# A change to a kernel

A Trainium2 kernel in Tile for eight cores. Each change is traced through the code before it is run; then its result is given, and at the end why.

## The inputs

From the reference program:

~~~python
D_MODEL = 1024
BATCH = 1
SEQ = 4096
DEPTH = 1
CHUNK = 64
MEM_LEN = 256
D_MIX = D_MODEL
HEAD_DIM = 64
SSM_WIDTH = D_MIX // 2
SSM_HEADS = SSM_WIDTH // HEAD_DIM
SSM_GROUPS = 2
SSM_STATE = 128
CONV_WIDTH = 4
CONV_DIM = SSM_WIDTH + 2 * SSM_GROUPS * SSM_STATE
SSM_IN = CONV_DIM + SSM_WIDTH + SSM_HEADS
RWKV_WIDTH = D_MIX // 4
RWKV_HEADS = RWKV_WIDTH // HEAD_DIM
DECAY_LORA = 64
AAA_LORA = 64
RWKV_IN = 4 * RWKV_WIDTH + DECAY_LORA + AAA_LORA
XATTN_WIDTH = D_MIX - SSM_WIDTH - RWKV_WIDTH
XATTN_HEADS = XATTN_WIDTH // HEAD_DIM
XATTN_IN = 2 * XATTN_WIDTH
IN_WIDTH = SSM_IN + RWKV_IN + XATTN_IN
NORM_EPS = 1e-6
LNX_EPS = 64e-5
L2_EPS = 1e-12
kernel_name = "hymba_ssd_rwkv7_memxattn_trunk"
_first_inputs = setup_float32
_narrow_inputs = setup_float32
~~~

The reference program's inputs, by name, type and shape, before any split over the cores:

~~~text
x: bfloat16 [1, 4096, 1024]
mem: bfloat16 [1, 256, 1024]
mem_norm_w: bfloat16 [1024]
w_mem_kv: bfloat16 [1024, 512]
pre_norm_w: bfloat16 [1, 1024]
w_in: bfloat16 [1, 1024, 3208]
conv_w: bfloat16 [1, 4, 1024]
conv_b: bfloat16 [1, 1024]
dt_bias: bfloat16 [1, 8]
a_log: bfloat16 [1, 8]
d_skip: bfloat16 [1, 8]
ssm_norm_w: bfloat16 [1, 512]
shift_mu: bfloat16 [1, 1152]
w0: bfloat16 [1, 256]
w2: bfloat16 [1, 64, 256]
a0: bfloat16 [1, 256]
a2: bfloat16 [1, 64, 256]
k_k: bfloat16 [1, 256]
k_a: bfloat16 [1, 256]
r_k: bfloat16 [1, 4, 64]
lnx_w: bfloat16 [1, 256]
lnx_b: bfloat16 [1, 256]
w_out: bfloat16 [1, 1024, 1024]
post_norm_w: bfloat16 [1, 1024]
~~~

## The kernel

This version passes the check below. Parts that the changes do not touch are left out, as marked.

~~~python
import numpy as np
import concourse.bass as bass
import concourse.tile as tile
from concourse import mybir
from concourse.libnrt import CoreAddress, get_dma_mask_from_physical, logical_to_physical_core_id
F32 = mybir.dt.float32
BF = mybir.dt.bfloat16
AF = mybir.ActivationFunctionType
OP = mybir.AluOpType
AX = mybir.AxisListType
T = 512
NT = 4
D = 1024
KC = 8
CX, CB, CC, CZ, CDT = 0, 512, 768, 1024, 1536
CR = 1544
CK, CV, CG, CL = CR + 256, CR + 512, CR + 768, CR + 1024
CQ = CR + 1152
CXG = CQ + 256
IN_W = 3208
GROUPS = [list(range(8))]
def input_shard_spec():
    return {}
def kernel(tc, ins, outs):
    nc = tc.nc
    V, S, G, PE, SP = nc.vector, nc.scalar, nc.gpsimd, nc.tensor, nc.sync
# ... lines 27 to 31 left out
    eye = np.eye(128, dtype=np.float32)
    si = np.arange(128)[:, None]
    ti = np.arange(128)[None, :]
    SU = (si < ti).astype(np.float32)
    U = (si <= ti).astype(np.float32)
    SL = (si > ti).astype(np.float32)
# ... lines 38 to 43 left out
    for p in range(8):
        for i in range(8):
            for j in range(8):
                tab[p, :, i * 8 + j] = 1.0 if i < j < p else 0.0
            tab[p, :, 64 + i] = 0.0 if i < p else -1e30
        tab[p, :, 72] = 1.0 if p > 0 else 0.0
    tab_d = nc.inline_tensor(tab, name="k_tab")
    class Meter:
        def __init__(self, eng, fixed, rate):
            self.eng, self.fixed, self.rate, self.t = eng, fixed, rate, 0.0
        def __getattr__(self, name):
            fn = getattr(self.eng, name)
            def call(*a, **k):
                o = k.get("out", a[0] if a else None)
                try:
                    n = 1
                    for d in o.shape[1:]:
                        n *= d
                    self.t += self.fixed + n * self.rate
                except (AttributeError, TypeError):
                    pass
                return fn(*a, **k)
            return call
    V = Meter(nc.vector, 65.0, 0.8)
    S = Meter(nc.scalar, 90.0, 0.85)
    def evac(dst, src, scale=None):
        lag = V.t - S.t
        if abs(lag) > 3000:
            V.t = S.t = 0.0
            V.t = 3000.0 if lag > 0 else 0.0
            S.t = 3000.0 if lag < 0 else 0.0
        if S.t <= V.t:
            S.activation(dst, src, AF.Copy)
        else:
            V.tensor_copy(out=dst, in_=src)
    from contextlib import ExitStack
    with ExitStack() as es:
        cp = es.enter_context(tc.sbuf_pool(name="const", bufs=1))
        wp = es.enter_context(tc.sbuf_pool(name="work", bufs=2))
        pp = es.enter_context(tc.psum_pool(name="ps", bufs=6))
        tp = es.enter_context(tc.psum_pool(name="tp", bufs=2))
        def ps():
            return pp.tile([128, 512], F32, name="ps", tag="ps")
        def tps():
            return tp.tile([128, 1024], BF, name="tps", tag="tps")
        def b1024(name):
            return wp.tile([128, D], BF, name=name, tag="b1024", bufs=5)
        def b512(name):
            return wp.tile([128, 512], BF, name=name, tag="b512", bufs=5)
        def f512(name):
            return wp.tile([128, 512], F32, name=name, tag="f512", bufs=2)
        x2 = x[0]
        def load_x(i):
            t = b1024("xrow")
            SP.dma_start(out=t[:], in_=x2[bass.ds(pid * 512 + i * 128, 128), :])
            return t
        cb = cp.tile([128, 8 * 128], BF, name="cb")
        pn = cp.tile([8, 128], BF, name="pn")
        xh = b1024("xh")
        tabt = cp.tile([128, 80], F32, name="tabt")
        cft = cp.tile([128, 256], F32, name="cft")
        xrows = [load_x(i) for i in range(NT)]
        S.dma_start(out=cb[:], in_=cbf_d[:, :])
        S.dma_start(out=pn[:], in_=ins["pre_norm_w"][0].rearrange("(n p) -> n p", p=128))
        S.preload_act_table_set("natural_log_exp_and_others")
        SP.dma_start(out=xh[0:3, :], in_=x2[bass.ds((pid * 512 + 4093) % 4096, 3), :])
        SP.dma_start(out=tabt[:], in_=tab_d[bass.ds(pid, 1), :, :].rearrange("a p f -> (a p) f"))
        ident = cb[:, 0:128]
        mask4 = cb[:, 128:384].unsqueeze(1).to_broadcast([128, 2, 256])
        sl4 = cb[:, 384:512].unsqueeze(1).to_broadcast([128, 4, 128])
        bdm = cb[:, 512:640]
        neg4 = cb[:, 640:768].unsqueeze(1).to_broadcast([128, 4, 128])
        hident = cb[:, 768:896]
        cmat = cb[:, 896:1024]
        triu = cft[:, 0:128]
        ones32 = cft[:, 128:256]
        prow = cp.tile([128, 128], BF, name="prow")
        V.memset(prow[:], 0.0)
        r0 = 0
        PR = {}
        def prow_load(names):
            nonlocal r0
            for nm, n in names:
                fl = ins[nm][:]
                while len(fl.shape) > 1:
                    fl = fl.flatten_outer_dims() if len(fl.shape) > 2 else fl.rearrange("a b -> (a b)")
                S.dma_start(out=prow[r0:r0 + n, :], in_=fl.rearrange("(n p) -> n p", p=128))
                PR[nm] = r0
                r0 += n
        prow_load([("shift_mu", 9), ("k_k", 2), ("k_a", 2), ("w0", 2), ("a0", 2), ("r_k", 2), ("conv_w", 32),
                   ("conv_b", 8), ("lnx_b", 2), ("ssm_norm_w", 4), ("mem_norm_w", 8)])
        win = ins["w_in"][0].rearrange("(c p) n -> p c n", p=128)
        wR = cp.tile([128, KC, CL - CDT], BF, name="wR", tag="W1")
        w3 = cp.tile([128, KC, 1152], BF, name="w3", tag="W3")
        wC = cp.tile([128, KC, 1024], BF, name="wC", tag="sC")
        wkv = cp.tile([128, KC, 512], BF, name="wkv", tag="sK")
        SP.dma_start(out=wR[:, :, 0:CV - CDT], in_=win[:, :, CDT:CV])
        SP.dma_start(out=w3[:, :, 0:640], in_=win[:, :, CL:IN_W])
        def bcast_row(name, n, src, eng):
            t = cp.tile([128, n], BF, name=name)
            eng.dma_start(out=t[:], in_=src.partition_broadcast(128))
            return t
        def vec(nm):
            fl = ins[nm]
            return fl[0] if len(fl.shape) == 2 else fl[:]
        w2p = cp.tile([128, 256], BF, name="w2p")
        a2p = cp.tile([128, 256], BF, name="a2p")
        G.memset(w2p[:], 0.0)
        G.memset(a2p[:], 0.0)
        SP.dma_start(out=w2p[0:64, :], in_=ins["w2"][0])
        SP.dma_start(out=a2p[64:128, :], in_=ins["a2"][0])
# ... lines 155 to 161 left out
        for i in range(2):
            mrow = cp.tile([128, D], BF, name=f"mrow{i}", tag=f"mq{i}")
# ... lines 164 to 169 left out
        postw = bcast_row("postw", 1024, vec("post_norm_w"), SP)
        def wcol(c, col, n=128):
            if col >= CL:
                return w3[:, c, col - CL:col - CL + n]
            if col >= CDT:
                return wR[:, c, col - CDT:col - CDT + n]
            if col >= CZ:
                return w3[:, c, 640 + col - CZ:640 + col - CZ + n]
            return wC[:, c, col:col + n]
        dp = cp.tile([128, 64], F32, name="dp")
        V.memset(dp[:, 40:41], 1e-6)
        V.memset(dp[:, 43:44], 1.0)
        EPS, ONE = dp[:, 40:41], dp[:, 43:44]
        def rsqrt_act(dst, src, scale, bias):
            t = wp.tile([128, 16], F32, name="rsq_t", tag="rsq_t")
            n, np_ = src.shape[-1], src.shape[0]
            S.activation(t[0:np_, 0:n], src, AF.Ln, bias=bias, scale=scale)
            S.activation(dst, t[0:np_, 0:n], AF.Exp, scale=-0.5)
        I32 = mybir.dt.int32
        def rsqrt_dve(dst, src, scale, bias):
            n = src.shape[-1]
            t = wp.tile([128, 64], F32, name="nwt", tag="nwt", bufs=3)
            v, y, w = t[:, 0:n], t[:, 16:16 + n], t[:, 32:32 + n]
            V.tensor_scalar(v, src, scale, bias, OP.mult, OP.add)
            V.tensor_scalar(w.bitcast(I32), v.bitcast(I32), 1, None, OP.arith_shift_right)
            V.tensor_scalar(y.bitcast(I32), w.bitcast(I32), -1, 0x5F3759DF, OP.mult, OP.add)
            for k in range(2):
                V.scalar_tensor_tensor(w, y, -0.5, y, OP.mult, OP.mult)
                V.tensor_tensor(w, w, v, OP.mult)
                V.scalar_tensor_tensor(dst if k == 1 else y, w, 1.5, y, OP.add, OP.mult)
        HO = 4
        hT = cp.tile([128, KC, HO + T], BF, name="hT", tag="sH")
        junk = cp.tile([128, D], BF, name="junk")
        def norm_T(src, npart, pw, dst, mask=None, dve=False):
            ss = wp.tile([128, 1], F32, name="ss", tag="ss")
            S.activation(junk[0:npart, :], src, AF.Square, accum_out=ss[0:npart, :])
            rs = wp.tile([128, 1], F32, name="rs", tag="rs")
            if dve:
                rsqrt_dve(rs[:], ss[:], 1.0 / D, 1e-6)
            else:
                rsqrt_act(rs[0:npart, :], ss[0:npart, :], 1.0 / D, EPS[0:npart, :])
            if mask is not None:
                V.tensor_tensor(rs[0:npart, :], rs[0:npart, :], mask[0:npart, :], OP.mult)
            xs = wp.tile([128, D], BF, name="xs", tag="xs", bufs=2)
            V.tensor_scalar(xs[0:npart, :], src, rs[0:npart, :], None, OP.mult)
            t = tps()
            for c in range(KC):
                PE.transpose(t[:, c * 128:c * 128 + npart], xs[0:npart, c * 128:(c + 1) * 128], ident[0:npart, 0:npart])
            V.tensor_tensor(dst, t[:].rearrange("p (c q) -> p c q", c=KC)[:, :, 0:npart],
                            pw.unsqueeze(2).to_broadcast([128, KC, npart]), OP.mult)
        ptp = tps()
        PE.transpose(ptp[:, 0:8], pn[:], ident[0:8, 0:8])
        prn = cp.tile([128, 8], F32, name="prn")
        V.tensor_copy(out=prn[:], in_=ptp[:, 0:8])
        for i in range(NT):
            norm_T(xrows[i][:], 128, prn[:], hT[:, :, HO + i * 128:HO + (i + 1) * 128])
        norm_T(xh[0:3, :], 3, prn[:], hT[:, :, 1:4], mask=tabt[:, 72:73])
        ptp = tps()
        PE.transpose(ptp[:, 0:128], prow[:], ident)
        par = cp.tile([128, 128], F32, name="par")
        V.tensor_copy(out=par[:], in_=ptp[:, 0:128])
        def P1(nm, i):
            return par[:, PR[nm] + i:PR[nm] + i + 1]
        def PN(nm, a, b):
            return par[:, PR[nm] + a:PR[nm] + b]
        mu2 = cp.tile([128, 9, 2], F32, name="mu2")
        V.tensor_scalar(mu2[:, :, 0], PN("shift_mu", 0, 9), -1.0, 1.0, OP.mult, OP.add)
        V.tensor_copy(out=mu2[:, :, 1], in_=PN("shift_mu", 0, 9))
        V.tensor_scalar(dp[:, 9:11], PN("k_k", 0, 2), -1.0, None, OP.mult)
        V.tensor_scalar(dp[:, 11:13], PN("k_a", 0, 2), 0.5, None, OP.mult)
        V.tensor_scalar(dp[:, 13:15], PN("k_a", 0, 2), -0.5, 1.0, OP.mult, OP.add)
        V.tensor_scalar(dp[:, 15:17], PN("w0", 0, 2), 0.5, None, OP.mult)
        V.tensor_scalar(dp[:, 17:19], PN("a0", 0, 2), 0.5, None, OP.mult)
        V.tensor_scalar(dp[:, 19:27], PN("conv_b", 0, 8), 0.5, None, OP.mult)
        V.tensor_scalar(dp[:, 27:29], PN("lnx_b", 0, 2), 0.5, None, OP.mult)
        def proj(col):
            p = ps()
            for c in range(KC):
                PE.matmul(p[:], lhsT=wcol(c, col), rhs=hT[:, c, HO:HO + T], start=(c == 0), stop=(c == KC - 1))
            return p
        rt = {"r0": (CR, 0), "r1": (CR + 128, 1), "k0": (CK, 2), "k1": (CK + 128, 3), "v0": (CV, 4),
              "v1": (CV + 128, 5), "g0": (CG, 6), "g1": (CG + 128, 7), "lat": (CL, 8)}
        hal = tp.tile([128, 512], F32, name="hal", tag="tps")
        halr, halc = hal[:, 0:64], hal[:, 64:128]
        halcs = cp.tile([128, 8, 4], BF, name="halcs")
        def rP(nm):
            col, f = rt[nm]
            p = proj(col)
            h = halr[:, f * 4:f * 4 + 3]
            for c in range(KC):
                PE.matmul(h, lhsT=wcol(c, col), rhs=hT[:, c, 1:4], start=(c == 0), stop=(c == KC - 1))
            A1 = b512("A1")
            A2 = wp.tile([128, 2 + T], BF, name="A2", tag="Ur", bufs=3)
            S.activation(A1[:], p[:], AF.Copy, scale=mu2[:, f, 0:1])
            S.activation(A2[:, 2:2 + T], p[:], AF.Copy, scale=mu2[:, f, 1:2])
            V.tensor_scalar(A2[:, 1:2], halr[:, f * 4 + 2:f * 4 + 3], mu2[:, f, 1:2], None, OP.mult)
            return A1, A2
        def rS(st, dst, eng=None):
            A1, A2 = st
            (eng or V).tensor_tensor(dst[:], A1[:], A2[:, 1:1 + T], OP.add)
            return dst
        KE = cp.tile([128, 4, T], BF, name="KE", tag="sY")
        NE = cp.tile([128, 4, T], BF, name="NE", tag="sE")
        kk = [KE[:, 0, :], KE[:, 1, :]]
        kb = [KE[:, 2, :], KE[:, 3, :]]
        sm = cp.tile([128, 16, 32], F32, name="sm")
        u_, au, e1, l1, dt_, dA, acs, eacs, dte, nacs, tot, a8 = [sm[:, k, :] for k in range(12)]
        etot = sm[:, 12, :]
        dAh = cp.tile([128, 2, 32], BF, name="dAh")
        def b8(t8):
            return t8.unsqueeze(1).to_broadcast([128, 4, 8])
        def v48(t):
            return t.rearrange("p (i h) -> p i h", i=4)
        def dt_mm():
            dtp = ps()
            for i in range(NT):
                for c in range(KC):
                    PE.matmul(dtp[:, i * 8:(i + 1) * 8], lhsT=hT[:, c, HO + i * 128:HO + (i + 1) * 128],
                              rhs=wcol(c, CDT, 8), start=(c == 0), stop=(c == KC - 1))
            V.tensor_tensor(v48(u_), v48(dtp[:, 0:32]), b8(dtb[:]), OP.add)
            V.scalar_tensor_tensor(au, u_, -1.0, u_, OP.mult, OP.min)
# ... lines 291 to 293 left out
            S.activation(a8[:, 0:8], alog[:], AF.Exp)
            V.tensor_scalar(a8[:, 0:8], a8[:, 0:8], -1.0, None, OP.mult)
            V.tensor_tensor(v48(dA), v48(dt_), b8(a8[:, 0:8]), OP.mult)
            V.tensor_copy(out=dAh[:, 0, :], in_=dA)
            V.tensor_tensor(dAh[:, 1, :], dA, dAh[:, 0, :], OP.subtract)
            V.tensor_tensor(dA, dAh[:, 0, :], dAh[:, 1, :], OP.add)
        def dt_cum():
            acp = ps()
            PE.matmul(acp[:, 0:32], lhsT=triu, rhs=dA, start=True, stop=True)
            PE.matmul(acp[:, 32:64], lhsT=ones32, rhs=dA, start=True, stop=True)
            V.tensor_copy(out=acs, in_=acp[:, 0:32])
            V.tensor_scalar(nacs, acp[:, 0:32], -1.0, None, OP.mult)
            V.tensor_copy(out=tot, in_=acp[:, 32:64])
            S.activation(eacs, acs, AF.Exp)
            V.tensor_tensor(dte, tot, acs, OP.subtract)
            S.activation(dte, dte, AF.Exp)
            V.tensor_tensor(dte, dte, dt_, OP.mult)
            S.activation(etot, tot, AF.Exp)
        def k_shift(f, st):
            rS(st, KE[:, 2 + f])
            sq = b512("sq")
            S.activation(sq[:], kb[f], AF.Square, scale=dp[:, 9 + f:10 + f])
            return sq
        def k_norm(f, sq):
            n2 = ps()
            PE.matmul(n2[:], lhsT=bdm, rhs=sq[:], start=True, stop=True)
            ln = f512("lnk")
            V.tensor_scalar(ln[:], n2[:], 1e-18, None, OP.max)
            S.activation(ln[:], ln[:], AF.Ln)
            ri = b512("rik")
            S.activation(ri[:], ln[:], AF.Exp, scale=-0.5)
            V.scalar_tensor_tensor(kk[f], kb[f], dp[:, 9 + f:10 + f], ri[:], OP.mult, OP.mult)
        stk0 = rP("k0")
        stk1 = rP("k1")
        sq0 = k_shift(0, stk0)
        stl = rP("lat")
        sq1 = k_shift(1, stk1)
        k_norm(0, sq0)
        dt_mm()
        str0 = rP("r0")
        k_norm(1, sq1)
        dt_cum()
        tl = cp.tile([128, T], BF, name="tl", tag="tl")
        rS(stl, tl)
        S.activation(tl[0:64, :], tl[0:64, :], AF.Tanh)
        rst = cp.tile([128, T], BF, name="rst", tag="rst")
        G.memset(rst[:], 1.0)
        G.memset(rst[:].rearrange("p (i t) -> p i t", i=NT)[:, :, 0:1], 0.0)
        EM = float(-np.exp(-0.5) * 0.5)
        Dc, km, BT, KT = [], [], [], []
        epall = cp.tile([128, 2, NT, 130], BF, name="epall", tag="ep")
        Epos = [epall[:, 0], epall[:, 1]]
        bon = cp.tile([128, 16], F32, name="bon")
        AZ = cp.tile([128, 2, NT, 2, 2, 128], BF, name="AZ")
# ... lines 348 to 350 left out
        HP = [slice(0, 64), slice(64, 128)]
        def decay(f):
            wps = ps()
            PE.matmul(wps[:], lhsT=w2p[:, f * 128:(f + 1) * 128], rhs=tl[:], start=True, stop=True)
            aps = ps()
            PE.matmul(aps[:], lhsT=a2p[:, f * 128:(f + 1) * 128], rhs=tl[:], start=True, stop=True)
            th = f512("thw")
            S.activation(th[:], wps[:], AF.Tanh, bias=dp[:, 15 + f:16 + f], scale=0.5)
            V.tensor_scalar(th[:], th[:], EM, EM, OP.mult, OP.add)
            pc = f512("pc")
            V.tensor_tensor_scan(pc[:], rst[:], th[:], 0.0, OP.mult, OP.add)
            tha = b512("tha")
            S.activation(tha[:], aps[:], AF.Tanh, bias=dp[:, 17 + f:18 + f], scale=0.5)
            en = NE[:, f, :]
            S.activation(en, pc[:], AF.Exp, scale=-1.0)
# ... lines 366 to 368 left out
            dc = cp.tile([128, NT], F32, name=f"dc{f}")
# ... lines 370 to 373 left out
            kmf = b512("kmf")
            V.tensor_scalar(kmf[:], tha[:], dp[:, 11 + f:12 + f], dp[:, 13 + f:14 + f], OP.mult, OP.add)
            bt = cp.tile([128, T], BF, name=f"bt{f}", tag=f"bt{f}")
            V.tensor_tensor(bt[:], ana[:], kk[f], OP.mult)
# ... lines 378 to 381 left out
            kmo = cp.tile([128, T], BF, name=f"km{f}", tag=f"km{f}")
            V.tensor_tensor(kmo[:], kmf[:], kb[f], OP.mult)
            km.append(kmo)
            kt = cp.tile([128, T], BF, name=f"kt{f}", tag=f"kt{f}")
            V.tensor_tensor(kt[:], kmo[:], en, OP.mult)
            BT.append(bt); KT.append(kt)
        def r_fin(f, st):
            rb = NE[:, 2 + f, :]
            rS(st, rb)
            for h in range(2):
                (V if h else G).tensor_tensor(AZ[HP[h], f, :, h, 1, :], rb[HP[h], :].rearrange("p (i t) -> p i t", i=NT),
                                              Epos[f][HP[h], :, 2:130], OP.mult)
            pr = b512("prod")
            V.scalar_tensor_tensor(pr[:], rb, P1("r_k", f), km[f][:], OP.mult, OP.mult)
            return pr
        def bonus(f, pr):
            pb = ps()
            for i in range(NT):
                for h in range(2):
                    PE.matmul(pb[:, i * 2 + h:i * 2 + h + 1], lhsT=pr[:, i * 128:(i + 1) * 128],
                              rhs=bdm[:, h * 64:h * 64 + 1], start=True, stop=True)
            V.tensor_scalar(bon[:].rearrange("p (i f h) -> p i f h", i=NT, f=2)[:, :, f, :],
                            pb[:, 0:8].rearrange("p (i h) -> p i h", i=NT), 0.5, None, OP.mult)
        vT = cp.tile([128, 2, T], BF, name="vT", tag="sV")
        def v_fin(f, st):
            rS(st, vT[:, f])
        def gate(p, dst):
            th = b512("thg")
            S.activation(th[:], p[:], AF.Tanh, scale=0.5)
            V.scalar_tensor_tensor(dst, th[:], 1.0, p[:], OP.add, OP.mult)
        rg = cp.tile([128, 2, T], BF, name="rg")
        str1 = rP("r1")
        decay(0)
        stv0 = rP("v0")
        decay(1)
        pr0 = r_fin(0, str0)
        stv1 = rP("v1")
        pr1 = r_fin(1, str1)
        v_fin(0, stv0)
        bonus(0, pr0)
        bonus(1, pr1)
        v_fin(1, stv1)
        for n in range(8):
            for c in range(KC):
                PE.matmul(halc[:, n * 4:n * 4 + 3], lhsT=wcol(c, n * 128), rhs=hT[:, c, 1:4], start=(c == 0), stop=(c == KC - 1))
        V.tensor_copy(out=halcs[:, :, 0:3], in_=halc[:, 0:32].rearrange("p (n k) -> p n k", n=8)[:, :, 0:3])
        yloc = cp.tile([128, NT, 256], BF, name="yloc")
        vtok = cp.tile([128, NT, 256], BF, name="vtok")
        QT = cp.tile([128, NT, 2, 128], BF, name="QT")
        QGt = cp.tile([128, NT, 2, 128], BF, name="QGt", tag="ep")
        GX = cp.tile([128, NT + 1, 2, 256], BF, name="GX")
        G.memset(GX[:, 0, :, 128:256], 0.0)
        for f in range(2):
            G.tensor_copy(out=GX[:, 0, f, 0:128], in_=ident)
        def zv(ap, f, h):
            return ap.rearrange("p (f k h d) -> p f k h d", f=2, k=2, h=2)[:, f, :, h, :]
        def unit(i):
            sl = slice(i * 128, (i + 1) * 128)
            t = tps()
            for f in range(2):
                PE.transpose(t[:, f * 128:(f + 1) * 128], BT[f][:, sl], ident)
                PE.transpose(t[:, 256 + f * 128:256 + (f + 1) * 128], KT[f][:, sl], ident)
                PE.transpose(t[:, 512 + f * 128:512 + (f + 1) * 128], vT[:, f, sl], ident)
            tk = wp.tile([128, 512], BF, name="tk", tag="tk", bufs=2)
            evac(tk[:], t[:, 0:512])
            V.tensor_copy(out=vtok[:, i, :], in_=t[:, 512:768])
            pv = ps()
            for f in range(2):
                PE.matmul(pv[:, f * 128:(f + 1) * 128], lhsT=vT[:, f, sl], rhs=cmat, start=True, stop=True)
            vc = wp.tile([128, 256], BF, name="vc", tag="vc", bufs=2)
            evac(vc[:], pv[:, 0:256])
# ... lines 453 to 455 left out
            for f in range(2):
                arz = AZ[:, f, i].rearrange("p h a t -> p (h a t)")
                p1 = ps()
                PE.matmul(p1[:], lhsT=BT[f][:, sl], rhs=arz, start=True, stop=True)
                m1 = wp.tile([128, 512], BF, name="m1", tag="m1", bufs=4)
                V.tensor_tensor(m1[:].rearrange("p (h q) -> p h q", h=2), p1[:].rearrange("p (h q) -> p h q", h=2), mask4, OP.mult)
                for h in range(2):
                    PE.matmul(p3[:, (f * 2 + h) * 128:(f * 2 + h + 1) * 128], lhsT=AZ[:, f, i, h, 0, :], rhs=BT[f][:, sl],
                              start=True, stop=True)
                p2 = ps()
                PE.matmul(p2[:], lhsT=KT[f][:, sl], rhs=arz, start=True, stop=True)
                m2 = wp.tile([128, 512], BF, name="m2", tag="m2", bufs=4)
                V.tensor_tensor(m2[:].rearrange("p (h q) -> p h q", h=2), p2[:].rearrange("p (h q) -> p h q", h=2), mask4, OP.mult)
                m1s.append(m1); m2s.append(m2)
                yield
            M = wp.tile([128, 4, 128], BF, name="Mc", tag="Mc", bufs=4)
            V.tensor_tensor(M[:], p3[:].rearrange("p (u t) -> p u t", u=4), sl4, OP.mult)
            MT = [m1s[u // 2][:, (u % 2) * 256:(u % 2) * 256 + 128] for u in range(4)]
            z = ps()
            for f in range(2):
                for h in range(2):
                    zf = zv(z[:], f, h)
                    PE.matmul(zf[:, 0, :], lhsT=AZ[:, f, i, h, 0, :], rhs=ident[:, h * 64:(h + 1) * 64], start=True, stop=True)
                    PE.matmul(zf[:, 1, :], lhsT=m2s[f][:, h * 256:h * 256 + 128],
                              rhs=vc[:, f * 128 + h * 64:f * 128 + (h + 1) * 64], start=True, stop=True)
            zb = wp.tile([128, 512], BF, name="zb", tag="zb", bufs=4)
            evac(zb[:], z[:])
            yield
            for lev in range(7):
                if lev < 6:
                    pmt = ps()
                    for u in range(4):
                        PE.matmul(pmt[:, u * 128:(u + 1) * 128], lhsT=M[:, u, :], rhs=MT[u], start=True, stop=True)
                    if lev < 5:
                        pm = ps()
                        for u in range(4):
                            PE.matmul(pm[:, u * 128:(u + 1) * 128], lhsT=MT[u], rhs=M[:, u, :], start=True, stop=True)
                z = ps()
                on_act = S.t < V.t - 2500
                if on_act:
                    PE.matmul(z[:], lhsT=ident, rhs=zb[:], start=True, stop=False)
                for u in range(4):
                    PE.matmul(zv(z[:], u // 2, u % 2), lhsT=MT[u], rhs=zv(zb[:], u // 2, u % 2), start=not on_act,
                              stop=(u == 3 or not on_act))
                zo = zb
                zb = wp.tile([128, 512], BF, name="zb", tag="zb", bufs=4)
                if on_act:
                    S.activation(zb[:], z[:], AF.Copy)
                else:
                    V.tensor_tensor(zb[:], z[:], zo[:], OP.add)
                if lev < 6:
                    MT2 = wp.tile([128, 4, 128], BF, name="MTc", tag="MTc", bufs=4)
                    evac(MT2[:].rearrange("p u t -> p (u t)"), pmt[:])
                    if lev < 5:
                        M2 = wp.tile([128, 4, 128], BF, name="Mc", tag="Mc", bufs=4)
                        evac(M2[:].rearrange("p u t -> p (u t)"), pm[:])
                        M = M2
                    MT = [MT2[:, u, :] for u in range(4)]
                yield
            W = [zb[:, f * 256:f * 256 + 128] for f in range(2)]
            U_ = [zb[:, f * 256 + 128:f * 256 + 256] for f in range(2)]
            pg = ps()
            for f in range(2):
                o = f * 256
                PE.matmul(pg[:, o:o + 128], lhsT=ident, rhs=ident, start=(f == 0), stop=False)
                PE.matmul(pg[:, o:o + 128], lhsT=W[f], rhs=tk[:, f * 128:(f + 1) * 128], start=False, stop=False)
                PE.matmul(pg[:, o + 128:o + 256], lhsT=tk[:, f * 128:(f + 1) * 128], rhs=U_[f], start=False, stop=False)
                PE.matmul(pg[:, o + 128:o + 256], lhsT=tk[:, 256 + f * 128:256 + (f + 1) * 128], rhs=vc[:, f * 128:(f + 1) * 128],
                          start=False, stop=(f == 1))
            gh = wp.tile([128, 4, 128], BF, name="gh", tag="gh", bufs=2)
            V.tensor_tensor(gh[:], pg[:].rearrange("p (g t) -> p g t", g=4), bdm.unsqueeze(1).to_broadcast([128, 4, 128]), OP.mult)
            pq = ps()
            for f in range(2):
                for h in range(2):
                    PE.matmul(pq[:, (f * 2 + h) * 128:(f * 2 + h + 1) * 128], lhsT=W[f], rhs=m1s[f][:, h * 256 + 128:h * 256 + 256],
                              start=True, stop=True)
            for h in range(2):
                V.tensor_tensor(QT[HP[h], i, :, :], pq[HP[h], :].rearrange("p (f h t) -> p f h t", f=2, h=2)[:, :, h, :],
# ... lines 534 to 536 left out
            for f in range(2):
                o = f * 256
                PE.matmul(pc_[:, o:o + 256], lhsT=gh[:, f * 2, :], rhs=GX[:, i, f, :], start=(f == 0), stop=False)
                PE.matmul(pc_[:, o + 128:o + 256], lhsT=ident, rhs=gh[:, f * 2 + 1, :], start=False, stop=(f == 1))
            for f in range(2):
                S.activation(GX[:, i + 1, f, :], pc_[:, f * 256:(f + 1) * 256], AF.Copy, scale=Dc[f][:, i:i + 1])
            py_ = ps()
            first = True
            for f in range(2):
                for h in range(2):
                    o = f * 128 + h * 64
                    PE.matmul(py_[:, o:o + 64], lhsT=m1s[f][:, h * 256 + 128:h * 256 + 256], rhs=U_[f][:, h * 64:(h + 1) * 64],
                              start=first, stop=False)
                    first = False
                    PE.matmul(py_[:, o:o + 64], lhsT=m2s[f][:, h * 256 + 128:h * 256 + 256],
                              rhs=vc[:, o:o + 64], start=False, stop=(f == 1 and h == 1))
            evac(yloc[:, i, :], py_[:, 0:256])
            yield
        cv = cp.tile([128, 8, T], BF, name="cv", tag="cv")
        xs2 = cp.tile([128, 2, NT, 512], BF, name="xs2", tag="sK")
        xtok, Sst = xs2[:, 0], xs2[:, 1]
        btok = cp.tile([128, NT, 256], BF, name="btok")
        dskb = cp.tile([128, 8, 64], BF, name="dskb", tag="tl")
        sx = cp.tile([128, 528], BF, name="sx", tag="rst")
        def hb8(t, i):
            return t[:, i * 8:(i + 1) * 8].unsqueeze(2).to_broadcast([128, 8, 64])
        def v88(a):
            return a.rearrange("p (h d) -> p h d", h=8)
        gath = {}
        def cP(f):
            p = proj(f * 128)
            Uc = wp.tile([128, HO + T], BF, name="Uc", tag="Uc", bufs=2)
            evac(Uc[:, HO:HO + T], p[:])
            G.tensor_copy(out=Uc[:, 1:4], in_=halcs[:, f, 0:3])
            dcv = wp.tile([128, 4, 128], BF, name="dcv", tag="dcv", bufs=2)
            cw = par[:, PR["conv_w"]:PR["conv_w"] + 32].rearrange("p (j f) -> p j f", j=4)[:, :, f]
            G.tensor_tensor(dcv[:], hident.unsqueeze(1).to_broadcast([128, 4, 128]), cw.unsqueeze(2).to_broadcast([128, 4, 128]), OP.mult)
            return Uc, dcv
        def cS(f, st):
            Uc, dcv = st
            q = ps()
            r = PR["conv_b"] + f
            PE.matmul(q[:], lhsT=prow[:], rhs=hident[:, r:r + 1].to_broadcast([128, 512]), start=True, stop=False)
            for j in range(4):
                PE.matmul(q[:], lhsT=dcv[:, j, :], rhs=Uc[:, 1 + j:1 + j + T], start=False, stop=(j == 3))
            th = b512("thc")
            S.activation(th[:], q[:], AF.Tanh)
            V.scalar_tensor_tensor(cv[:, f, :], th[:], 1.0, q[:], OP.add, OP.mult)
        def ssm_conv():
            order = [4, 5, 0, 1, 2, 3, 6, 7]
            st = cP(order[0])
            yield
            for n in range(8):
                nx = cP(order[n + 1]) if n < 7 else None
                yield
                cS(order[n], st)
                st = nx
                yield
                if n == 6:
                    for i in range(NT):
                        t = tps()
                        sl = slice(i * 128, (i + 1) * 128)
                        for f in range(6):
                            PE.transpose(t[:, f * 128:(f + 1) * 128], cv[:, f, sl], ident)
                        S.activation(xtok[:, i, :], t[:, 0:512], AF.Copy)
                        V.tensor_copy(out=btok[:, i, :], in_=t[:, 512:768])
                        yield
            G.tensor_copy(out=dskb[:], in_=dsk[:].unsqueeze(2).to_broadcast([128, 8, 64]))
            for i in range(NT):
                xw = b512("xw")
                V.tensor_tensor(v88(xw[:]), v88(xtok[:, i, :]), hb8(dte, i), OP.mult)
                p = ps()
                for g in range(2):
                    PE.matmul(p[:, g * 256:(g + 1) * 256], lhsT=btok[:, i, g * 128:(g + 1) * 128], rhs=xw[:, g * 256:(g + 1) * 256],
                              start=True, stop=True)
                if i == 0:
                    evac(Sst[:, 0, :], p[:])
                else:
                    tm = f512("stm")
                    G.tensor_tensor(v88(tm[:]), v88(Sst[:, i - 1, :]), hb8(etot, i), OP.mult)
# ... lines 617 to 619 left out
            tot2 = wp.tile([128, 16], F32, name="tot2")
# ... lines 621 to 626 left out
        zs = cp.tile([128, NT, 512], BF, name="zs", tag="sE")
        def zproj():
            for i in range(NT):
                p = ps()
                for c in range(KC):
                    PE.matmul(p[:], lhsT=hT[:, c, HO + i * 128:HO + (i + 1) * 128], rhs=wcol(c, CZ, 512), start=(c == 0), stop=(c == KC - 1))
                gate(p, zs[:, i, :])
                yield
        ydx = cp.tile([128, NT, 512], BF, name="ydx", tag="sY")
        def ssd(i):
            sl = slice(i * 128, (i + 1) * 128)
            dm = wp.tile([128, 8, 128], BF, name="dm", tag="b1024", bufs=5)
            for hg in range(2):
                p = ps()
                PE.matmul(p[:].rearrange("p (u t) -> p u t", u=4), lhsT=ident, rhs=neg4, start=True, stop=False)
                for h4 in range(4):
                    h = hg * 4 + h4
                    for k in range(2):
                        PE.matmul(p[:, h4 * 128:(h4 + 1) * 128],
                                  lhsT=dAh[:, k, i * 8 + h:i * 8 + h + 1].to_broadcast([128, 128]),
                                  rhs=cb[:, 256:384], start=False, stop=(h4 == 3 and k == 1))
                for h4 in range(4):
                    h = hg * 4 + h4
# ... lines 650 to 652 left out
            for g in range(2):
                PE.matmul(pg[:, g * 128:(g + 1) * 128], lhsT=cv[:, 4 + g, sl], rhs=cv[:, 6 + g, sl], start=True, stop=True)
            gs = wp.tile([128, 2, 128], BF, name="gs", tag="gs")
            V.tensor_copy(out=gs[:].rearrange("p g q -> p (g q)"), in_=pg[:, 0:256])
            for g in range(2):
                V.tensor_tensor(dm[:, g * 4:(g + 1) * 4, :], dm[:, g * 4:(g + 1) * 4, :],
                                gs[:, g, :].unsqueeze(1).to_broadcast([128, 4, 128]), OP.mult)
            xdt = b512("xdt")
            G.tensor_tensor(v88(xdt[:]), v88(xtok[:, i, :]), hb8(dt_, i), OP.mult)
# ... lines 662 to 665 left out
            for h in range(8):
                PE.matmul(py[:, h * 64:(h + 1) * 64], lhsT=dm[:, h, :], rhs=xdt[:, h * 64:(h + 1) * 64], start=True, stop=True)
            V.tensor_tensor(ydx[:, i, :], py[:], xd[:], OP.add)
            yield
        mT = cp.tile([128, KC, 256], BF, name="mT", tag="sB2")
        ktz = cp.tile([128, 2, 2, 256], BF, name="ktz")
        vz = cp.tile([128, 2, 4, 128], BF, name="vz")
        xg = cp.tile([128, 2, T], BF, name="xg", tag="mq0")
        qT = cp.tile([128, 2, T], BF, name="qT", tag="mq1")
        yT = cp.tile([128, KC, T], BF, name="yT", tag="sH")
        def memkv():
# ... lines 677 to 679 left out
            for i in range(2):
                norm_T(mrows[i][:], 128, PN("mem_norm_w", 0, 8), mT[:, :, i * 128:(i + 1) * 128], dve=True)
                yield
            for f in range(2):
                p = ps()
                for c in range(KC):
                    PE.matmul(p[:, 0:256], lhsT=wkv[:, c, f * 128:(f + 1) * 128], rhs=mT[:, c, :], start=(c == 0), stop=(c == KC - 1))
                V.tensor_scalar(ktz[0:64, f, 0, :], p[0:64, 0:256], 0.125, None, OP.mult)
# ... lines 688 to 697 left out
        def qgproj():
            for f in range(2):
                p = proj(CQ + f * 128)
                evac(qT[:, f, :], p[:])
                yield
            for f in range(2):
                p = proj(CXG + f * 128)
                gate(p, xg[:, f, :])
                yield
        def gproj():
            stg0 = rP("g0")
            yield
            stg1 = rP("g1")
            yield
            gate(rS(stg0, b512("gs0"), G), rg[:, 0, :])
            yield
            gate(rS(stg1, b512("gs1"), G), rg[:, 1, :])
            yield
        def xattn(i):
            sl = slice(i * 128, (i + 1) * 128)
            rsum = wp.tile([128, 4], F32, name="rsum", tag="rsum")
            nmx = wp.tile([128, 4], F32, name="nmx", tag="nmx")
            pm = wp.tile([128, 4, 256], BF, name="pmt", tag="b1024", bufs=5)
# ... lines 721 to 738 left out
            pT = wp.tile([128, 2, 4, 128], BF, name="pT", tag="b1024", bufs=5)
# ... lines 740 to 766 left out
        def drain(fill):
            for g_ in fill:
                for _ in g_:
                    pass
# ... lines 771 to 773 left out
        xm = cp.tile([128, 2, 256], BF, name="xm", tag="km1")
# ... lines 775 to 777 left out
        V.tensor_copy(out=xm[:, :, 0:128], in_=tg[:, 0:256].rearrange("p (f g) -> p f g", f=2))
        G.tensor_copy(out=xm[:, :, 128:256], in_=GX[:, NT, :, 128:256])
        gat = cp.tile([128, 8 * 1040], BF, name="gat", tag="W1")
# ... lines 781 to 789 left out
        wo = cp.tile([128, KC, D], BF, name="wo", tag="sC")
        SP.dma_start(out=wo[:], in_=ins["w_out"][0].rearrange("(c p) n -> p c n", p=128))
        xres = []
        lws = cp.tile([128, 8, 8], F32, name="lws")
        cume = cp.tile([128, NT, 8], F32, name="cume")
        Sb0 = cp.tile([128, 512], BF, name="Sb0", tag="km0")
        Sbs = [Sb0[:]] + [Sst[:, i, :] for i in range(NT - 1)]
        def ssm_prefix():
            totall_ = wp.tile([128, 8, 8], F32, name="totall")
# ... lines 799 to 826 left out
        def wo_scale():
            for c in range(4):
                G.tensor_scalar(wo[:, c, :], wo[:, c, :], P1("ssm_norm_w", c), None, OP.mult)
                yield
        ssg = cp.tile([128, NT, 2], F32, name="ssg")
        rgg = cp.tile([128, NT, 2], F32, name="rgg")
# ... lines 833 to 858 left out
        bv = cp.tile([128, NT, 256], BF, name="bv", tag="sV")
        lnw2 = cp.tile([128, 256], BF, name="lnw2")
        xpre = cp.tile([128, 8, 256], BF, name="xpre", tag="sB2")
        Xin = cp.tile([128, 256], BF, name="Xin")
# ... lines 863 to 888 left out
        def rwkv_fin(ii):
# ... lines 890 to 901 left out
            st = wp.tile([128, 2, 8], F32, name="lst", tag="lst")
# ... lines 903 to 922 left out
        recv = [nc.dram_tensor(f"recv{i}", [8, 128, D], BF, kind="Internal") for i in range(NT)]
        fins = {}
        def outp(i):
            sl = slice(i * 128, (i + 1) * 128)
            pos = [ps(), ps()]
            ss = wp.tile([128, 2], F32, name="ssf", tag="ssf")
            s1 = wp.tile([128, 2], F32, name="s1f", tag="s1f")
# ... lines 930 to 945 left out
        def chain(*gs):
            for g_ in gs:
                yield from g_
# ... lines 949 to 971 left out
~~~

## The check

Each version is built for the chip and then run in the instruction-level simulator with its race detector on. The run must end, and the outputs must be finite and agree with the reference within bounds. A version can fail by a data race, a semaphore race, a deadlock, NaN or inf, wrong values, a read of memory that it has not written, or a refusal by the build. The simulator fills memory that was never written with NaN and refuses most reads of bytes that still belong to an earlier tile. Tile gives a tile its slot at its first write; tiles of one tag take their slots in the order in which the code first writes them, while other ready work may be reordered; a deadlock over slots is found when the kernel is built. The race detector takes semaphore waits and drains, with what follows from them, as order. Queue order serves between TensorE's matmuls and transposes, except in the row-tile case below; on another engine it does not order a compute instruction's write after an earlier compute instruction's read, whatever the distance. It also counts as data races, when nothing orders them, two engines on one PSUM bank and 32-partition quadrant, reads included; two matmuls from different row tiles of one tiling mode into one bank and quadrant; and two Pool instructions in which different Q7 cores both read or both write the same 16 partitions, the cores being counted from each operand's start partition. A wait on an engine's compute instruction covers its earlier compute instructions. Most reads of SBUF or PSUM bytes last written under another tensor's name are refused, padding included.

## Change 1, to the kernel above

~~~diff
--- before.py
+++ after.py
@@ -121,17 +121,16 @@
         V.memset(prow[:], 0.0)
         r0 = 0
         PR = {}
-        def prow_load(names):
-            nonlocal r0
+        def prow_load(names, eng):
+            nonlocal r0, prow
             for nm, n in names:
                 fl = ins[nm][:]
                 while len(fl.shape) > 1:
                     fl = fl.flatten_outer_dims() if len(fl.shape) > 2 else fl.rearrange("a b -> (a b)")
-                S.dma_start(out=prow[r0:r0 + n, :], in_=fl.rearrange("(n p) -> n p", p=128))
+                eng.dma_start(out=prow[r0 % 128:r0 % 128 + n, :], in_=fl.rearrange("(n p) -> n p", p=128))
                 PR[nm] = r0
                 r0 += n
-        prow_load([("shift_mu", 9), ("k_k", 2), ("k_a", 2), ("w0", 2), ("a0", 2), ("r_k", 2), ("conv_w", 32),
-                   ("conv_b", 8), ("lnx_b", 2), ("ssm_norm_w", 4), ("mem_norm_w", 8)])
+        prow_load([("shift_mu", 9), ("k_k", 2), ("k_a", 2), ("w0", 2), ("a0", 2), ("r_k", 2)], S)
         win = ins["w_in"][0].rearrange("(c p) n -> p c n", p=128)
         wR = cp.tile([128, KC, CL - CDT], BF, name="wR", tag="W1")
         w3 = cp.tile([128, KC, 1152], BF, name="w3", tag="W3")
@@ -139,6 +138,11 @@
         wkv = cp.tile([128, KC, 512], BF, name="wkv", tag="sK")
         SP.dma_start(out=wR[:, :, 0:CV - CDT], in_=win[:, :, CDT:CV])
         SP.dma_start(out=w3[:, :, 0:640], in_=win[:, :, CL:IN_W])
+        prow1 = prow
+        prow = prow2 = cp.tile([128, 128], BF, name="prow2")
+        V.memset(prow2[:], 0.0)
+        r0 = 128
+        prow_load([("conv_w", 32), ("conv_b", 8), ("lnx_b", 2), ("ssm_norm_w", 4), ("mem_norm_w", 8)], G)
         def bcast_row(name, n, src, eng):
             t = cp.tile([128, n], BF, name=name)
             eng.dma_start(out=t[:], in_=src.partition_broadcast(128))
@@ -200,9 +204,14 @@
         HO = 4
         hT = cp.tile([128, KC, HO + T], BF, name="hT", tag="sH")
         junk = cp.tile([128, D], BF, name="junk")
-        def norm_T(src, npart, pw, dst, mask=None, dve=False):
+        def norm_T(src, npart, pw, dst, mask=None, dve=False, sq_dve=False):
+            if sq_dve:
+                junk2 = b1024("junk2")
             ss = wp.tile([128, 1], F32, name="ss", tag="ss")
-            S.activation(junk[0:npart, :], src, AF.Square, accum_out=ss[0:npart, :])
+            if sq_dve:
+                V.scalar_tensor_tensor(junk2[0:npart, :], src, 1.0, src, OP.mult, OP.mult, accum_out=ss[0:npart, :])
+            else:
+                S.activation(junk[0:npart, :], src, AF.Square, accum_out=ss[0:npart, :])
             rs = wp.tile([128, 1], F32, name="rs", tag="rs")
             if dve:
                 rsqrt_dve(rs[:], ss[:], 1.0 / D, 1e-6)
@@ -222,12 +231,12 @@
         prn = cp.tile([128, 8], F32, name="prn")
         V.tensor_copy(out=prn[:], in_=ptp[:, 0:8])
         for i in range(NT):
-            norm_T(xrows[i][:], 128, prn[:], hT[:, :, HO + i * 128:HO + (i + 1) * 128])
+            norm_T(xrows[i][:], 128, prn[:], hT[:, :, HO + i * 128:HO + (i + 1) * 128], sq_dve=(i == 0))
         norm_T(xh[0:3, :], 3, prn[:], hT[:, :, 1:4], mask=tabt[:, 72:73])
         ptp = tps()
-        PE.transpose(ptp[:, 0:128], prow[:], ident)
-        par = cp.tile([128, 128], F32, name="par")
-        V.tensor_copy(out=par[:], in_=ptp[:, 0:128])
+        PE.transpose(ptp[:, 0:32], prow1[0:32, :], ident[0:32, 0:32])
+        par = cp.tile([128, 192], F32, name="par")
+        V.tensor_copy(out=par[:, 0:32], in_=ptp[:, 0:32])
         def P1(nm, i):
             return par[:, PR[nm] + i:PR[nm] + i + 1]
         def PN(nm, a, b):
@@ -240,8 +249,11 @@
         V.tensor_scalar(dp[:, 13:15], PN("k_a", 0, 2), -0.5, 1.0, OP.mult, OP.add)
         V.tensor_scalar(dp[:, 15:17], PN("w0", 0, 2), 0.5, None, OP.mult)
         V.tensor_scalar(dp[:, 17:19], PN("a0", 0, 2), 0.5, None, OP.mult)
-        V.tensor_scalar(dp[:, 19:27], PN("conv_b", 0, 8), 0.5, None, OP.mult)
-        V.tensor_scalar(dp[:, 27:29], PN("lnx_b", 0, 2), 0.5, None, OP.mult)
+        def params2():
+            ptp2 = tps()
+            PE.transpose(ptp2[:, 0:64], prow2[0:64, :], ident[0:64, 0:64])
+            V.tensor_copy(out=par[:, 128:192], in_=ptp2[:, 0:64])
+            V.tensor_scalar(dp[:, 27:29], PN("lnx_b", 0, 2), 0.5, None, OP.mult)
         def proj(col):
             p = ps()
             for c in range(KC):
@@ -249,20 +261,30 @@
             return p
         rt = {"r0": (CR, 0), "r1": (CR + 128, 1), "k0": (CK, 2), "k1": (CK + 128, 3), "v0": (CV, 4),
               "v1": (CV + 128, 5), "g0": (CG, 6), "g1": (CG + 128, 7), "lat": (CL, 8)}
-        hal = tp.tile([128, 512], F32, name="hal", tag="tps")
-        halr, halc = hal[:, 0:64], hal[:, 64:128]
         halcs = cp.tile([128, 8, 4], BF, name="halcs")
+        halrs = cp.tile([128, 9], BF, name="halrs")
+        def halos(names, convs=()):
+            hal = ps()
+            fs = [rt[nm][1] for nm in names]
+            for nm in names:
+                col, f = rt[nm]
+                for c in range(KC):
+                    PE.matmul(hal[:, f * 4:f * 4 + 3], lhsT=wcol(c, col), rhs=hT[:, c, 1:4], start=(c == 0), stop=(c == KC - 1))
+            for n in convs:
+                for c in range(KC):
+                    PE.matmul(hal[:, 64 + n * 4:64 + n * 4 + 3], lhsT=wcol(c, n * 128), rhs=hT[:, c, 1:4], start=(c == 0), stop=(c == KC - 1))
+            for f in fs:
+                V.tensor_scalar(halrs[:, f:f + 1], hal[:, f * 4 + 2:f * 4 + 3], mu2[:, f, 1:2], None, OP.mult)
+            if convs:
+                V.tensor_copy(out=halcs[:, :, 0:3], in_=hal[:, 64:96].rearrange("p (n k) -> p n k", n=8)[:, :, 0:3])
         def rP(nm):
             col, f = rt[nm]
             p = proj(col)
-            h = halr[:, f * 4:f * 4 + 3]
-            for c in range(KC):
-                PE.matmul(h, lhsT=wcol(c, col), rhs=hT[:, c, 1:4], start=(c == 0), stop=(c == KC - 1))
             A1 = b512("A1")
             A2 = wp.tile([128, 2 + T], BF, name="A2", tag="Ur", bufs=3)
             S.activation(A1[:], p[:], AF.Copy, scale=mu2[:, f, 0:1])
             S.activation(A2[:, 2:2 + T], p[:], AF.Copy, scale=mu2[:, f, 1:2])
-            V.tensor_scalar(A2[:, 1:2], halr[:, f * 4 + 2:f * 4 + 3], mu2[:, f, 1:2], None, OP.mult)
+            G.tensor_copy(out=A2[:, 1:2], in_=halrs[:, f:f + 1])
             return A1, A2
         def rS(st, dst, eng=None):
             A1, A2 = st
@@ -323,8 +345,10 @@
             ri = b512("rik")
             S.activation(ri[:], ln[:], AF.Exp, scale=-0.5)
             V.scalar_tensor_tensor(kk[f], kb[f], dp[:, 9 + f:10 + f], ri[:], OP.mult, OP.mult)
+        halos(["k0", "k1", "r0", "r1"])
         stk0 = rP("k0")
         stk1 = rP("k1")
+        halos(["lat", "v0", "v1", "g0", "g1"])
         sq0 = k_shift(0, stk0)
         stl = rP("lat")
         sq1 = k_shift(1, stk1)
@@ -418,13 +442,11 @@
         stv1 = rP("v1")
         pr1 = r_fin(1, str1)
         v_fin(0, stv0)
+        halos([], range(8))
+        params2()
         bonus(0, pr0)
         bonus(1, pr1)
         v_fin(1, stv1)
-        for n in range(8):
-            for c in range(KC):
-                PE.matmul(halc[:, n * 4:n * 4 + 3], lhsT=wcol(c, n * 128), rhs=hT[:, c, 1:4], start=(c == 0), stop=(c == KC - 1))
-        V.tensor_copy(out=halcs[:, :, 0:3], in_=halc[:, 0:32].rearrange("p (n k) -> p n k", n=8)[:, :, 0:3])
         yloc = cp.tile([128, NT, 256], BF, name="yloc")
         vtok = cp.tile([128, NT, 256], BF, name="vtok")
         QT = cp.tile([128, NT, 2, 128], BF, name="QT")
@@ -575,8 +597,8 @@
         def cS(f, st):
             Uc, dcv = st
             q = ps()
-            r = PR["conv_b"] + f
-            PE.matmul(q[:], lhsT=prow[:], rhs=hident[:, r:r + 1].to_broadcast([128, 512]), start=True, stop=False)
+            r = PR["conv_b"] - 128 + f
+            PE.matmul(q[:], lhsT=prow2[:], rhs=hident[:, r:r + 1].to_broadcast([128, 512]), start=True, stop=False)
             for j in range(4):
                 PE.matmul(q[:], lhsT=dcv[:, j, :], rhs=Uc[:, 1 + j:1 + j + T], start=False, stop=(j == 3))
             th = b512("thc")
~~~

### Trace

1. Hunks in order.
   - `prow_load(names, eng)`: row index `r0 % 128`, target is the nonlocal `prow`; the first call keeps 19 rows on the Scalar queue.
   - New const tile `prow2` [128,128] BF: memset, `r0 = 128`, 54 rows loaded on the GpSimd queue.
   - `norm_T` gains `sq_dve`: a new tile `junk2` of tag `b1024`, and the square plus sum on Vector into `ss`.
   - The `i == 0` call sets `sq_dve`.
   - `par` becomes [128,192]; columns 0:32 come from `prow1[0:32]`. `params2` fills columns 128:192, and dp 27:29 moves into it; dp 19:27 is dropped.
   - `hal` leaves the `tps` tag; `halos` uses `ps()`; new `halrs` [128,9]; `A2[:, 1:2]` is written by GpSimd.
   - Three `halos` calls and one `params2` call are placed; the old conv halo loop goes.
   - `cS` reads `prow2` with the row offset reduced by 128.

2. Parameter rows. First call: 9+2+2+2+2+2 = 19, so r_k sits at 17:19, inside the 32 rows transposed. Second call: conv_w 128:160, conv_b 160:168, lnx_b 168:170, ssm_norm_w 170:174, mem_norm_w 174:182. In `prow2` these are rows 0:32, 32:40, 40:42, 42:46, 46:54. `params2` transposes rows 0:64 into `par[:, 128:192]`, so row j lands in column 128+j, which equals `PR[nm] + i`. The memset covers rows 54:64. Columns 32:128 of `par` are never written; the printed reads go through PR and stay out of them. This closes.

3. `cS`: r = 160-128+f = 32+f. With `lhsT=prow2[:]` the contraction over 128 rows picks row 32+f, which is conv_b chunk f; the remaining rows are zero or are multiplied by a zero of `hident`. The value is as before.

4. Is any `par` read earlier than `params2`? The early mu2 and dp lines use shift_mu, k_k, k_a, w0 and a0, all in columns 0:32; `r_fin` uses r_k. conv_w, ssm_norm_w and mem_norm_w are read in functions and generators defined after the `params2()` call. Whether a left-out line reads dp 19:27 is not shown.

5. `halos`. The first trip has f = 2, 3, 0, 1 at columns f*4 to f*4+3; the second has 8, 4, 5, 6, 7; the third has columns 64 to 96. All fit in 512 fp32, one bank. Each accumulation group runs its eight matmuls to the end before the next opens, so a `start` that clears the bank's bits breaks no open group: the Trainium skill's PSUM page says that only bits are cleared, not data. Vector evacuates afterwards. `halrs[:, f]` is written for k0, k1, r0 and r1 before the first `rP`, and for lat, v and g before `rP("lat")`. The GpSimd copy reads and writes SBUF only, so it is legal. The `tps` tag loses a long-lived tile, which only frees a slot.

6. Space: `prow2` adds 256 bytes per partition, `par` 256, `halrs` a padded line. The growth is small and the total cannot be formed.

7. Slots of tag `b1024`, `bufs=5`. The first writes in code order are `load_x` for i = 0, 1, 2, 3 (four DMAs), then `SP.dma_start(out=xh[0:3, :], ...)`. That makes five tiles in five slots: xrow0, xrow1, xrow2, xrow3, xh. Each is read only in its own `norm_T` call, which comes later. The next first write of the tag is now `V.scalar_tensor_tensor(junk2[0:npart, :], src, 1.0, src, ..., accum_out=ss[0:npart, :])` in the i = 0 call. It is the sixth tile, so it needs one of the five to be released.

8. Can xrow0 be released first? Its last printed reader is `V.tensor_scalar(xs[0:npart, :], src, rs[0:npart, :], ...)` in the same call. That needs `rs`, which needs `rsqrt_act` on `ss`, and `ss` is written by the very instruction that is waiting for a slot. Furthermore, that instruction itself reads xrow0. So xrow0 cannot be released before junk2 has its slot.

9. Can xrow1, xrow2, xrow3 or xh be released first by work moved ahead? Each needs its own `tensor_scalar`, and before that its own `S.activation(junk..., accum_out=ss)`. `ss` is one tag of the pool `work` with two slots, and the tiles of one tag are first written in code order: ss for i = 1 cannot be written before ss for i = 0, whose first write is the blocked junk2 instruction. The `rs` and `xs` tags repeat the same order. So the i = 1, 2, 3 and halo calls all stand behind the blocked instruction.

10. Correction check on the count: could xh take its slot later than junk2 and leave one free? The first write of xh is the SP DMA placed well before the norm calls, and the tag's order follows the code, so xh is ahead of junk2. Could the tag have more slots? `b1024` prints `bufs=5`, as do the later users `dm`, `pm` and `pT`; the diff changes none of them. In the version before, the Scalar square wrote the const tile `junk`, so no sixth slot was needed at this point. A left-out `b1024` user placed earlier could only add pressure.

11. The cycle is therefore: junk2's first write waits for a `b1024` release; every release waits for a norm call; every norm call waits for the `ss` that the junk2 instruction writes. No timing opens it, and the build's scheduler is where such a cycle is found.

12. Does the build refuse something sooner? The Vector square takes two SBUF inputs with the same start partition and an fp32 accumulator. The Trainium skill's Vector pages treat an accumulator output as part of an op, though no printed text settles this exact form; no refusal is evident. The 32- and 64-row transposes use matching identity corners.

13. Weighing: parameter layout, halo values and PSUM use close. The slot cycle on `b1024` is certain on every schedule and is met while the kernel is built, ahead of any run. The forecast is a deadlock.

Verdict before the run: it deadlocks (chance of passing: 4 in 100).

### Result

The version deadlocked.

~~~text
concourse.bass_interp.DeadlockException: Deadlock detected!
Tile junk2_187 (needed by I-189, InstTensorScalarPtr from kernel.py::65) is waiting for a slot of tag 'b1024' of pool 'work' (bufs=5); all of that tag's slots are held by xh_115, xrow_118, xrow_120, xrow_122, xrow_124.
Tile gat_1992 (needed by I-1994, InstRemoteDMABroadcastHostgenTriggerAnt from kernel.py::805) is waiting for a slot of tag 'W1' of pool 'const' (bufs=1); all of that tag's slots are held by wR_139.
Tile wo_2002 (needed by I-2003, InstDMACopy from kernel.py::813) is waiting for a slot of tag 'sC' of pool 'const' (bufs=1); all of that tag's slots are held by wC_141.
If the tiles on a line above must be live at the same time, raise bufs= for their tag or give some of them another tag.
Core 0, ins I-192, InstActivation from kernel.py::65 deadlocked waiting for instruction I-189, InstTensorScalarPtr from kernel.py::65 to complete in instruction I-192
Core 0, ins I-193, InstActivation from kernel.py::65 deadlocked waiting for instruction I-192, InstActivation from kernel.py::65 to complete in instruction I-193
Core 0, ins I-197, InstMatmult from kernel.py::226 deadlocked waiting for instruction I-195, InstTensorScalarPtr from kernel.py::65 to complete in instruction I-197
Core 0, ins I-198, InstMatmult from kernel.py::226 deadlocked waiting for instruction I-195, InstTensorScalarPtr from kernel.py::65 to complete in instruction I-198
Core 0, ins I-198, InstMatmult from kernel.py::226 deadlocked waiting for instruction I-197, InstMatmult from kernel.py::226 to start in instruction I-198
Core 0, ins I-199, InstMatmult from kernel.py::226 deadlocked waiting for instruction I-197, InstMatmult from kernel.py::226 to start in instruction I-199
Core 0, ins I-200, InstMatmult from kernel.py::226 deadlocked waiting for instruction I-195, I
~~~

## Trying a fix

Steps 7 to 11 found it: `junk2_187` is the sixth `b1024` tile, against `xh_115` and four `xrow` tiles in `bufs=5`. The `gat_1992` and `wo_2002` waits are downstream. The square's discarded result can use `xs`, which the same call overwrites on Vector, needing no sixth slot.

~~~diff
--- before.py
+++ after.py
@@ -206,9 +206,8 @@
         junk = cp.tile([128, D], BF, name="junk")
         def norm_T(src, npart, pw, dst, mask=None, dve=False, sq_dve=False):
-            if sq_dve:
-                junk2 = b1024("junk2")
+            xs = wp.tile([128, D], BF, name="xs", tag="xs", bufs=2)
             ss = wp.tile([128, 1], F32, name="ss", tag="ss")
             if sq_dve:
-                V.scalar_tensor_tensor(junk2[0:npart, :], src, 1.0, src, OP.mult, OP.mult, accum_out=ss[0:npart, :])
+                V.scalar_tensor_tensor(xs[0:npart, :], src, 1.0, src, OP.mult, OP.mult, accum_out=ss[0:npart, :])
             else:
                 S.activation(junk[0:npart, :], src, AF.Square, accum_out=ss[0:npart, :])
@@ -220,5 +219,4 @@
             if mask is not None:
                 V.tensor_tensor(rs[0:npart, :], rs[0:npart, :], mask[0:npart, :], OP.mult)
-            xs = wp.tile([128, D], BF, name="xs", tag="xs", bufs=2)
             V.tensor_scalar(xs[0:npart, :], src, rs[0:npart, :], None, OP.mult)
             t = tps()
~~~

The first `xs` slot is free when the Vector square starts, so `ss` can be written and the row slots can be released. The later `tensor_scalar` overwrites the square before the transposes read `xs`; no buffer is added. The slot cycle is gone. What remains is what it hid: the meaning of `accum_out` on this Vector form, and the new `halos` placement against left-out weight loads. None shows a fault in print, so a pass is likely. Chance of passing: 80 in 100.

The patched version passed the check.

The pass confirms that the build completes and the values agree, with the Vector square and its `accum_out` kept; the patched version was not run on a chip. The patch cures the fault. It adds no buffer and no order, since the later write of `xs` already follows the square through `ss` and `rs`, and it gives up no part of the change. The `halos` and `params2` hunks passed with the rest, but no run tested them alone.

## Why change 1 failed

The deciding rule comes from the statement of the check: a tile takes its slot at its first write, and the tiles of one tag are first written in code order. A full tag therefore moves on only if one holder can be released without the waiting write, and here none can.

Before the change, the square of each norm call went to `junk`, a tile of the pool `const` outside the tag, so no input row had to be released first.

On a chip. The build stops while the instructions are being ordered, so no program exists and nothing reaches a chip.

The trace in hindsight. Steps 7 to 9 decided it, and the holders that the message names match their count.

In step 3, "the remaining rows are zero or are multiplied by a zero" goes beyond the printed code. Rows 54:128 of `prow2` are zero by the memset, but rows 0:54 hold parameters and need the zeros of `hident`, which is cut from `cb`, and what `cbf_d` puts there is left out. "The value is as before" thus rested partly on a left-out line; the kernel before the change used the same `hident` column form with `prow`, and the patched version passes with it.

Step 4's doubt about dp 19:27 and step 12's about the accumulator form are settled for the check by the patched version, which keeps both parts of the change. Step 6 formed no total; the patched version keeps those tiles, and its build shows that they fit.

To carry over. When a new scratch tile joins a rotating tag, count the tiles of that tag already written whose last use is still to come at its first write, and check whether any of them can be released without the instruction that is waiting for the slot.
